# Transformer layer: dilated attention with convolution, then top-4 mixture of 32 experts

A Trainium2 kernel in raw Bass, and a series of changes to it. Each change is traced through the code, then its result is given.

The kernel gives each engine its own instruction stream in one block, and semaphores order every hand-over between the streams. The front part normalises `x`, projects it in high and low halves on the tensor engine, and runs eight attention heads beside a gated convolution, with Pool building the per-head score bias in the two slots of `bias_h`. After the output projection, routing picks four of 32 experts per token and writes token lists to DRAM. An expert loop then runs one job per expert and round: Pool gathers rows, SP streams weights through a ring of 12 slots, and the scalar, vector and Pool engines between them load, spread and apply the biases. Many expert buffers are placed by `overlay` on bytes that earlier tensors have used, so their first writes must come after the last use of those tensors.

## The inputs

The reference program's inputs, by name, type and shape:

~~~text
x: float32 [1, 512, 1024]
mix_norm_g: float32 [1, 1024]
w_in: float32 [1, 1024, 3072]
conv_w: float32 [1, 3, 512]
attn_out_norm_g: float32 [1, 512]
conv_out_norm_g: float32 [1, 512]
w_out: float32 [1, 1024, 1024]
ffn_norm_g: float32 [1, 1024]
w_router: float32 [1, 1024, 32]
b_router: float32 [1, 32]
w_gate_up: float32 [1, 32, 1024, 2048]
b_gate_up: float32 [1, 32, 2048]
w_down: float32 [1, 32, 1024, 1024]
b_down: float32 [1, 32, 1024]
final_norm_g: float32 [1024]
~~~

## The kernel

This version passes the check below. Parts that the changes do not touch are left out, as marked.

~~~python
from contextlib import ExitStack
import math
import concourse.bass as bass
from concourse import mybir
P = 128
F32 = mybir.dt.float32
F32R = mybir.dt.float32r
I32 = mybir.dt.int32
U32 = mybir.dt.uint32
ALU = mybir.AluOpType
ACT = mybir.ActivationFunctionType
AX = mybir.AxisListType
SEQ, D_MODEL = 512, 1024
TT = SEQ // P
KD = D_MODEL // P
HEADS, HEAD_DIM = 8, 64
AW = HEADS * HEAD_DIM
CW = D_MODEL - AW
NA, NC_ = AW // P, CW // P
BRANCHES = ((128, 1), (512, 4), (2048, 16))
E, TOPK = 32, 4
D_FF = D_MODEL
EPS = 1e-5
LIMIT, ALPHA = 7.0, 1.702
CHUNK = 2048
RAW_FRONT, SPLIT_FRONT = 4, 2
RAW = 12
GU_CHUNKS = D_MODEL // P
DN_CHUNKS = D_FF // (2 * P)
JOB = GU_CHUNKS + DN_CHUNKS
IN_FLIGHT = 3
BODY = 1
TURNS = BODY * JOB // RAW
FIRST = 2
TILE = 96
GROUP = 32
GROUPS = TILE // GROUP
QUARTER = D_MODEL // 4
COLS = P // GROUP
ROUNDS = -(-SEQ // TILE)
LIST = (ROUNDS + 1) * TILE
ROWS = E * LIST
NONE = 65535
MASKED = -1e30
def front_chunks():
    q, k, v, gb, gc, u = (AW // P * i for i in range(6))
    qk = [("qk", q + p, k + p) for p in range(NA)]
    conv = [("conv", gb, gc), ("conv", u, u + 1), ("conv", gb + 1, gc + 1),
            ("conv", u + 2, u + 3), ("conv", gb + 2, gc + 2), ("conv", gb + 3, gc + 3)]
    return [qk[0], ("v", v, v + 1), ("v", v + 2, v + 3), qk[1], conv[0], qk[2], conv[1], qk[3],
            conv[2], conv[3], conv[4], conv[5]]
CONV_TILES = [("gb", 0), ("gc", 0), ("u", 0), ("u", 1), ("gb", 1), ("gc", 1),
              ("u", 2), ("u", 3), ("gb", 2), ("gc", 2), ("gb", 3), ("gc", 3)]
CONV_DONE = [2, 5, 9, 11]
def build(nc, x, mix_norm_g, w_in, conv_w, attn_out_norm_g, conv_out_norm_g, w_out, ffn_norm_g,
          w_router, b_router, w_gate_up, b_gate_up, w_down, b_down, final_norm_g, out):
    chunks = front_chunks()
    N_IN = len(chunks)
    N_FRONT = N_IN + D_MODEL // (2 * P)
    tiles_of = [TT if c[0] == "v" else 2 for c in chunks]
    first_tile = [sum(tiles_of[:i]) for i in range(N_IN + 1)]
    xn_rows = nc.dram_tensor("xn_rows", (SEQ, D_MODEL), F32, kind="Internal").ap()
    lists = nc.dram_tensor("lists", (ROWS, 4), U32, kind="Internal").ap()
    sum_rows = nc.dram_tensor("sum_rows", (SEQ, D_MODEL), F32, kind="Internal").ap()
    ctx = ExitStack()
    def sb(name, shape, dt=F32):
        return ctx.enter_context(nc.sbuf_tensor(name, shape, dt))
    def sem(name):
        return ctx.enter_context(nc.semaphore(name))
    def overlay(offset, *tensors):
        with ExitStack() as c:
            if offset:
                c.enter_context(nc.sbuf_tensor(f"before_{tensors[0][0]}", [P, offset // 4], F32))
            got = [c.enter_context(nc.sbuf_tensor(n, s, d)) for n, s, d in tensors]
        return got if len(got) > 1 else got[0]
    with ctx:
        raw01 = sb("raw01", [P, RAW_FRONT, CHUNK])
        with ExitStack() as front_only:
            hi01 = front_only.enter_context(nc.sbuf_tensor("hi01", [P, SPLIT_FRONT, CHUNK], F32R))
            lo01 = front_only.enter_context(nc.sbuf_tensor("lo01", [P, SPLIT_FRONT, CHUNK], F32R))
# ... lines 81 to 103 left out
        K, W = 1024, 896
# ... lines 105 to 142 left out
        y_out, raw_c, raw_d = overlay(64 * K, ("y_out", [P, D_MODEL], F32), ("raw_c", [P, 2, CHUNK], F32),
                                      ("raw_d", [P, 1, CHUNK], F32))
        b_dn, b_row, b_gu, raw_a, raw_e = overlay(98 * K, ("b_dn", [P, 2 * D_FF], F32), ("b_row", [P, 2, QUARTER], F32),
                                     ("b_gu", [P, 2, QUARTER], F32), ("raw_a", [P, 2, CHUNK], F32),
                                     ("raw_e", [P, 1, CHUNK], F32))
        g_fin_row = overlay(92 * K, ("g_fin_row", [P, D_MODEL], F32))
        with ExitStack() as expert_banks:
            gu_bank = expert_banks.enter_context(nc.psum_tensor("gu_bank", [P, GROUPS, 512], F32))
        bank = [ctx.enter_context(nc.psum_tensor(f"bank{i}", [P, 512], F32)) for i in range(8)]
        x_loaded = [sem(f"x_loaded{t}") for t in range(TT)]
        x_again = sem("x_again")
        params_loaded = sem("params_loaded")
        g_mix_loaded = sem("g_mix_loaded")
        front_loaded = [sem(f"front_loaded{i}") for i in range(RAW_FRONT)]
        consts_made = sem("consts_made")
        bits_ready, bias_ready = sem("bits_ready"), sem("bias_ready")
        pool_step, dve_step, act_step = sem("pool_step"), sem("dve_step"), sem("act_step")
        ss_x_ready, var_x_ready, std_x_ready = sem("ss_x_ready"), sem("var_x_ready"), sem("std_x_ready")
        rstd_x_ready, x_scaled, ones_made = sem("rstd_x_ready"), sem("x_scaled"), sem("ones_made")
        xT_turned, xnT_hi_ready, xnT_lo_ready = sem("xT_turned"), sem("xnT_hi_ready"), sem("xnT_lo_ready")
        front_hi, front_lo, mix_half_used = sem("front_hi"), sem("front_lo"), sem("mix_half_used")
        first_loaded = [sem("first_loaded0"), sem("first_loaded1")]
        first_hi, first_lo = sem("first_hi"), sem("first_lo")
        sums_taken = sem("sums_taken")
        proj_ready, proj_hi_ready, proj_taken = sem("proj_ready"), sem("proj_hi_ready"), sem("proj_taken")
        scores_ready, scores_taken = sem("scores_ready"), sem("scores_taken")
        max_ready, exp_ready, probs_ready = sem("max_ready"), sem("exp_ready"), sem("probs_ready")
        probs_turned, pT_act_ready, pT_dve_ready = sem("probs_turned"), sem("pT_act_ready"), sem("pT_dve_ready")
        pair_ready, pair_taken = sem("pair_ready"), sem("pair_taken")
# ... lines 172 to 188 left out
        entry_made, entry_ready = sem("entry_made"), sem("entry_ready")
        extra_ready = sem("extra_ready")
        lists_emptied, lists_ready = sem("lists_emptied"), sem("lists_ready")
        b_gu_loaded, b_dn_loaded = sem("b_gu_loaded"), sem("b_dn_loaded")
        b_gu_spread, b_dn_spread = sem("b_gu_spread"), sem("b_dn_spread")
        w_loaded = [sem(f"w_loaded{i}") for i in range(RAW)]
        w_used = sem("w_used")
        gather_list_loaded, x_gathered = sem("gather_list_loaded"), sem("x_gathered")
        x_got_cleared = sem("x_got_cleared")
        got_turned, xT_ready = sem("got_turned"), sem("xT_ready")
        gu_taken, gate_clamped, lin_clamped = sem("gu_taken"), sem("gate_clamped"), sem("lin_clamped")
        sig_ready, lin_gated, act_ready = sem("sig_ready"), sem("lin_gated"), sem("act_ready")
        aT_ready, b_row_cleared = sem("aT_ready"), sem("b_row_cleared")
        y_taken, y_ready = sem("y_taken"), sem("y_ready")
        scatter_list_loaded, y_stored = sem("scatter_list_loaded"), sem("y_stored")
        g_fin_loaded = sem("g_fin_loaded")
        sum_loaded = [sem(f"sum_loaded{t}") for t in range(TT)]
        ss_f_ready, var_f_ready, std_f_ready = sem("ss_f_ready"), sem("var_f_ready"), sem("std_f_ready")
        rstd_f_ready, out_ready, out_stored = sem("rstd_f_ready"), sem("out_ready"), sem("out_stored")
        def raw_slot(m):
            for ring in (raw01, raw_a, raw_d, raw_b, raw_e, raw_c):
                if m < ring.shape[1]:
                    return ring[:, m, :]
                m -= ring.shape[1]
        def gu_chunk(n, i):
            return i if n == 0 else n * JOB - DN_CHUNKS + i
        def dn_chunk(n, i):
            return n * JOB + 2 * GU_CHUNKS + i
        def last_dn_chunk(i):
            return FIRST * JOB - DN_CHUNKS + i
        def later(first, b, step):
            return first if isinstance(b, int) and b == 0 else b * step + first
        assert BODY * JOB == TURNS * RAW
        def expert(j):
            return j % E if isinstance(j, int) else j & (E - 1)
        def round_(j):
            return j // E if isinstance(j, int) else j >> (E.bit_length() - 1)
        def fixed(eng, value):
            return value if isinstance(value, int) else eng.snap(eng.to_reg(value))
        def job_no(eng, n, b):
            return fixed(eng, later(n, b, BODY))
        def turns_of(eng, b):
            return [fixed(eng, later(16 * (turn + 1), b, 16 * TURNS)) for turn in range(TURNS + 2)]
        def is_split(i):
            return next(c[0] for n, c in enumerate(chunks) if i < first_tile[n + 1]) == "qk"
        def conv_tile(c):
            return [t for i in range(N_IN) if chunks[i][0] == "conv" for t in range(first_tile[i], first_tile[i + 1])][c]
        def splits_to(i):
            return sum(is_split(n) for n in range(i + 1))
        def front_loads(s):
            return 32 * (s // RAW_FRONT + (s % RAW_FRONT != 0))
        def first_half(ring, n):
            return ring[:, 0, :].rearrange("p (k two n) -> p k two n", k=KD, two=2)[:, :, n, :]
        def bodies(eng):
            eng.wait_ge(extra_ready, 1)
            extra = eng.value_load(extra_sb[0:1, 0:1], min_val=0, max_val=ROUNDS - 1)
            jobs = extra * E + (E - FIRST + BODY - 1)
            return eng.snap(jobs if BODY == 1 else (jobs * 171) >> 9)
        def wait_used(eng, s):
            if s < N_IN:
                eng.wait_ge(proj_ready, first_tile[s + 1])
            elif (s - N_IN) % 2 == 0:
                eng.wait_ge(mix_half_used, (s - N_IN) // 2 + 1)
            else:
                eng.wait_ge(mix_ready, 2 * TT * ((s - N_IN) // 2 + 1))
        block = ctx.enter_context(nc.Block())
        @block.sync
        def _(sp):
# ... lines 257 to 259 left out
            for s in range(N_FRONT):
# ... lines 261 to 264 left out
                for n in range(2):
# ... lines 266 to 269 left out
                    else:
                        c = 2 * (s - N_IN) + n
                        src, dst = w_out[0, c * P:(c + 1) * P, :], slot[:, n * D_MODEL:(n + 1) * D_MODEL]
                    sp.dma_start(dst, src).then_inc(first_loaded[n] if s == 0 else front_loaded[s % RAW_FRONT], 16)
            def load_gu(e, i, m, b, turns):
                wait_slot(m, b, turns)
                sp.dma_start(raw_slot(m % RAW), w_gate_up[0, e, i * P:(i + 1) * P, :]).then_inc(w_loaded[m % RAW], 16)
            def load_dn(e, i, m, b, turns):
                wait_slot(m, b, turns)
                sp.dma_start(raw_slot(m % RAW),
                             w_down[0, e].rearrange("(p i h) n -> i p (h n)", p=P, i=DN_CHUNKS)[i])\
                  .then_inc(w_loaded[m % RAW], 16)
# ... lines 282 to 303 left out
            def job(n, b=0):
                j, turns = job_no(sp, n, b), turns_of(sp, b)
                e, before_e = fixed(sp, expert(j)), fixed(sp, expert(j - 1))
                for i in range(GU_CHUNKS):
                    load_gu(e, i, gu_chunk(n, i), b, turns)
                for i in range(DN_CHUNKS):
                    load_dn(before_e, i, dn_chunk(n - 1, i), b, turns)
            for i in range(GU_CHUNKS):
                load_gu(0, i, i, 0, turns_of(sp, 0))
            job(1)
            count = bodies(sp)
            with sp.Fori(0, count) as b:
                for n in range(FIRST, FIRST + BODY):
                    job(n, b)
            turns = turns_of(sp, count)
            last_e = fixed(sp, expert(later(FIRST - 1, count, BODY)))
            for i in range(DN_CHUNKS):
                load_dn(last_e, i, last_dn_chunk(i), count, turns)
            sp.wait_ge(extra_ready, 1)
            sp.wait_ge(lists_ready, 16 * TT * TOPK)
            sp.dma_start(g_fin_row[:, :], final_norm_g.partition_broadcast(P)).then_inc(g_fin_loaded, 16)
            stored, used = (fixed(sp, later(FIRST * n, count, BODY * n)) for n in (16, JOB))
            sp.wait_ge(y_stored, stored)
            sp.wait_ge(w_used, used)
# ... lines 328 to 334 left out
        def _(pool):
            steps = 0
            def made(ins):
                nonlocal steps
                steps += 1
                ins.then_inc(pool_step, 1)
                pool.wait_ge(pool_step, steps)
            pool.memset(ones[:, :], 1.0).then_inc(ones_made, 1)
            pool.iota(diff[:, :], pattern=[[-1, W]], base=(TT - 1) * P, channel_multiplier=1).then_inc(consts_made, 1)
            pool.memset(ident[:, :], 0.0).then_inc(pool_step, 1)
            steps += 1
            pool.wait_ge(pool_step, steps)
            pool.affine_select(out=ident[:, :], in_=ident[:, :], compare_op=ALU.not_equal, fill=1.0, base=0,
                               pattern=[[-1, P]], channel_multiplier=1).then_inc(consts_made, 1)
            pool.memset(z_sb[:, :], 0.0).then_inc(consts_made, 1)
            half = [w // 2 for w, _ in BRANCHES]
            pool.wait_ge(bits_ready, 3)
# ... lines 352 to 359 left out
            made(pool.tensor_scalar(log_m[:, :], seen[:, :], 0.0, MASKED, ALU.is_equal, ALU.mult))
            for m in range(2, len(BRANCHES) + 1):
                made(pool.tensor_scalar(seen_b[:, :], seen[:, :], float(m), math.log(m) * inv,
                                        ALU.is_equal, ALU.mult))
                made(pool.tensor_tensor(log_m[:, :], log_m[:, :], seen_b[:, :], ALU.add))
            def bias(h):
                slope = 2.0 ** (-8.0 * (h + 1) / HEADS)
                if h >= 2:
                    pool.wait_ge(scores_taken, (h - 1) * TT)
                made(pool.tensor_scalar(bias_h[:, h % 2, :], absd[:, :], -slope * HEAD_DIM ** 0.5, None, ALU.mult))
                pool.tensor_tensor(bias_h[:, h % 2, :], bias_h[:, h % 2, :], log_m[:, :], ALU.add)\
                    .then_inc(bias_ready, 1)
            bias(0)
            per_p = [(g_merge[:, 0:NA], attn_out_norm_g[0].rearrange("(k p) -> p k", p=P)),
                     (g_merge[:, NA:KD], conv_out_norm_g[0].rearrange("(k p) -> p k", p=P)),
                     (g_ffn[:, :], ffn_norm_g[0].rearrange("(k p) -> p k", p=P)),
                     (conv_c[:, 0, :], conv_w[0, 0].rearrange("(k p) -> p k", p=P)),
                     (conv_c[:, 1, :], conv_w[0, 1].rearrange("(k p) -> p k", p=P)),
                     (conv_c[:, 2, :], conv_w[0, 2].rearrange("(k p) -> p k", p=P)),
                     (g_ffn_row[:, :], ffn_norm_g[0].partition_broadcast(P)),
                     (b_r[:, :], b_router[0].partition_broadcast(P)),
                     (w_r[:, :, :], w_router[0].rearrange("(k p) e -> p k e", p=P))]
            for dst, src in per_p:
                pool.dma_start(dst, src, allow_slow_non_contiguous=True).then_inc(params_loaded, 16)
            def convolve(c):
# ... lines 385 to 392 left out
                pool.wait_ge(conv_ready, c + 1)
            pool.wait_ge(params_loaded, 16 * 9)
            for h in range(1, HEADS):
                bias(h)
                if h == 5:
                    convolve(0)
            for c in range(1, NC_):
                convolve(c)
            pool.wait_ge(scores_ready, HEADS * TT)
            for t in range(TT):
                pool.dma_start(x1[:, t, :], x[0, t * P:(t + 1) * P, :]).then_inc(x_again, 16)
            pool.wait_ge(pair_ready, NA)
            pool.memset(b_row[:, :, :], 0.0).then_inc(b_row_cleared, 1)
            made(pool.memset(empty[:, :], NONE))
            pool.dma_start(lists.rearrange("(p r) c -> p (r c)", p=P), empty[:, :]).then_inc(lists_emptied, 16)
            pool.iota(iota_e[:, :], pattern=[[1, E]], base=0, channel_multiplier=0,
                      allow_small_or_imprecise_dtypes=True).then_inc(consts_made, 1)
            pool.iota(base_e[:, :], pattern=[[LIST, E]], base=0, channel_multiplier=0,
                      allow_small_or_imprecise_dtypes=True).then_inc(consts_made, 1)
            pool.iota(token[:, :], pattern=[[P, TT]], base=-NONE, channel_multiplier=1,
                      allow_small_or_imprecise_dtypes=True).then_inc(consts_made, 1)
            made(pool.memset(before[:, :], 1.0))
            pool.affine_select(out=before[:, :], in_=before[:, :], compare_op=ALU.is_gt, fill=0.0, base=0,
                               pattern=[[1, P]], channel_multiplier=-1).then_inc(consts_made, 1)
            made(pool.memset(entry[:, :, :], 0))
            pool.iota(entry[:, :, 0].bitcast(I32), pattern=[[P, TT], [0, TOPK]], base=0, channel_multiplier=1)\
# ... lines 419 to 427 left out
            def list_row(j):
                return fixed(pool, expert(j) * LIST + round_(j) * TILE)
            def load_list(dst, row, done):
                pool.dma_start(dst[0:TILE, :], lists[bass.ds(row, TILE), :]).then_inc(done, 16)
            def gather(j):
                row, lists_, turned = list_row(j), fixed(pool, j * 16 - 16), fixed(pool, j * 2)
                pool.wait_ge(x_gathered, j * 16 - 16)
                load_list(gather_list, row, gather_list_loaded)
# ... lines 436 to 439 left out
            def gather_rows():
                pool.indirect_dma_start(out=x_got[0:TILE, :], out_offset=None, in_=xn_rows,
                                        in_offset=bass.IndirectOffsetOnAxis(ap=gather_list[0:TILE, 0:1], axis=0),
                                        bounds_check=last_token, oob_is_err=False).then_inc(x_gathered, 16)
            def scatter(j, after):
                pool.wait_ge(y_ready, fixed(pool, j + 1))
                then = after()
                pool.wait_ge(x1_stored, 16 * TT)
# ... lines 448 to 453 left out
            def spread_dn():
                pool.partition_broadcast(b_dn[:, 0:D_FF], b_dn[0:1, 0:D_FF]).then_inc(b_dn_spread, 1)
            def load_scatter_list(j, row):
                if not (isinstance(j, int) and j == 0):
                    pool.wait_ge(y_stored, j * 16)
                load_list(scatter_list, row, scatter_list_loaded)
# ... lines 460 to 472 left out
            def job(n, b=0):
                j = job_no(pool, n, b)
                gather(j + 1)
                if n > 1:
                    dn_loads = scatter(j - 2, lambda: fixed(pool, j * 16))
                else:
                    dn_loads = j * 16
                pool.wait_ge(b_dn_loaded, dn_loads)
                row = list_row(j - 1)
                spread_dn()
                load_scatter_list(j - 1, row)
# ... lines 484 to 498 left out
        def _(act):
# ... lines 500 to 511 left out
            def split_front(s):
                act.wait_ge(front_loaded[s % RAW_FRONT], front_loads(s))
                if s >= SPLIT_FRONT:
                    wait_used(act, s - SPLIT_FRONT)
                act.activation(hi01[:, s % SPLIT_FRONT, :], raw01[:, s % RAW_FRONT, :], ACT.Copy)\
                   .then_inc(front_hi, 1)
            def split_first(n):
                act.wait_ge(first_loaded[n], 16)
                act.activation(first_half(hi01, n), first_half(raw01, n), ACT.Copy)\
                   .then_inc(first_hi if n == 0 else front_hi, 1)
            split_first(0)
            act.wait_ge(g_mix_loaded, 16)
# ... lines 524 to 529 left out
            def take(s, n):
                i, kind = first_tile[s] + n, chunks[s][0]
                if kind != "qk":
                    return
                act.wait_ge(proj_ready, i + 1)
                act.activation(qk_hi[:, chunks[s][1] % 2, n, :], bank[i % 2][:, :], ACT.Copy).then_inc(proj_hi_ready, 1)
# ... lines 536 to 540 left out
            def take_pair(p):
                act.wait_ge(pair_ready, p + 1)
                act.activation(merged[:, p, :], bank[6][:, :], ACT.Copy).then_inc(pair_taken, 1)
                act.wait_ge(pair_taken, p + 1)
                if p:
                    act.wait_ge(sq_attn_summed, p)
                act.activation(sq_sb[:, 0, :], merged[:, p, :], ACT.Square).then_inc(sq_attn_ready, 1)
            def square_conv(c):
                act.wait_ge(conv_ready, c + 1)
                if c:
                    act.wait_ge(sq_conv_summed, c)
                act.activation(sq_sb[:, 1, :], merged[:, NA + c, :], ACT.Square).then_inc(sq_conv_ready, 1)
            for h in range(HEADS):
# ... lines 554 to 558 left out
                for t in range(TT):
                    act.activation(probs[:, t, :], probs[:, t, :], ACT.Exp, bias=neg_max[:, h * TT + t:h * TT + t + 1],
                                   scale=HEAD_DIM ** -0.5, accum_out=den[:, h * TT + t:h * TT + t + 1])\
                       .then_inc(exp_ready, 1)
                take(s, 0)
                if h and h % 2 == 0:
                    take_pair(h // 2 - 1)
                for c in range(0, TT, 2):
                    act.wait_ge(probs_turned, h * TT + c + 1)
                    act.activation(pT[:, h % 2, c, :], bank[4][:, :], ACT.Copy).then_inc(pT_act_ready, 1)
                if h in (5, 7):
                    square_conv((h - 5) // 2)
            take(N_IN - 2, 1)
            take_pair(NA - 1)
            split_front(N_IN)
            square_conv(2)
            def load_bias_gu(j):
                if isinstance(j, int) and j == 0:
                    act.wait_ge(b_row_cleared, 1)
                else:
                    act.wait_ge(b_gu_spread, j)
                row = b_gate_up[0, bass.ds(fixed(act, expert(j)), 1), :]
                act.dma_start(b_row[0:P:GROUP, :, :], row.rearrange("o (two q n) -> (o q) two n", two=2, q=COLS))\
                   .then_inc(b_gu_loaded, 16)
            def load_bias_dn(j):
                if not (isinstance(j, int) and j == 0):
                    act.wait_ge(y_taken, j)
                act.dma_start(b_dn[0:1, 0:D_FF], b_down[0, bass.ds(fixed(act, expert(j)), 1), :])\
                   .then_inc(b_dn_loaded, 16)
            wait_used(act, N_IN - 1)
            act.wait_ge(params_loaded, 16 * 9)
            def split_merged(k):
                if k >= NA:
                    act.wait_ge(conv_ready, k - NA + 1)
                act.activation(mT_hi[:, k, :], merged[:, k, :], ACT.Copy, scale=g_merge[:, k:k + 1])\
                   .then_inc(mT_hi_ready, 1)
            act.wait_ge(pair_taken, NA)
            for k in range(NA):
                split_merged(k)
            split_front(N_IN + 1)
            square_conv(3)
            for k in range(NA, KD):
                split_merged(k)
            act.wait_ge(var_g_ready, 1)
            act.activation(std_g, std_g, ACT.Sqrt).then_inc(std_g_ready, 1)
            act.wait_ge(probs_turned, HEADS * TT)
            split_front(N_IN + 2)
            split_front(N_IN + 3)
            load_bias_gu(0)
            load_bias_dn(0)
            def square_x1(t):
                act.wait_ge(mix_taken, TT * 2 + 2 * t + 2)
                act.dma_start(sum_rows[t * P:(t + 1) * P, :], x1[:, t, :]).then_inc(x1_stored, 16)
                if t:
                    act.wait_ge(ss_1_ready, t)
                act.activation(sq_x1[:, :], x1[:, t, :], ACT.Square, accum_out=ss_1[:, t:t + 1])\
                   .then_inc(ss_1_ready, 1)
            def take_x1T(t):
                act.wait_ge(x1_turned, 2 * t + 1)
                act.activation(x1T[:, 0:TT, t * P:(t + 1) * P],
                               bank[2 * t][:, :].rearrange("p (k n) -> p k n", k=TT), ACT.Copy)\
                   .then_inc(x1T_act_ready, 1)
# ... lines 621 to 637 left out
            for t in range(TT):
                if t < 2:
                    act.wait_ge(xn_dve_ready, t + 1)
                else:
                    act.wait_ge(xn_pool_ready, t - 1)
                act.dma_start(xn_rows[t * P:(t + 1) * P, :], xn[:, t, :]).then_inc(xn_stored, 16)
            def turned(j, dst, bank_ready, ready):
                for g in range(2):
                    act.wait_ge(bank_ready, j * 2 + (g + 1))
                    act.activation(dst[:, g * TT:(g + 1) * TT, :].rearrange("p k n -> p (k n)"), bank[6 + g][:, 0:TT * TILE],
                                   ACT.Copy).then_inc(ready, 1)
            def sigmoid(j):
                act.wait_ge(gate_clamped, j + 1)
                if not (isinstance(j, int) and j == 0):
                    act.wait_ge(act_ready, j)
                act.activation(sig_in[:, :, :], gate_in[:, :, :], ACT.Sigmoid, scale=ALPHA).then_inc(sig_ready, 1)
            def scale_y(j):
                act.wait_ge(scatter_list_loaded, j * 16 + 16)
                act.wait_ge(y_taken, j + 1)
                act.activation(y_out[0:TILE, :], y_out[0:TILE, :], ACT.Copy,
                               scale=scatter_list[0:TILE, 1:2].bitcast(F32)).then_inc(y_ready, 1)
            turned(0, xT, got_turned, xT_ready)
            sigmoid(0)
            def job(n, b=0):
                j = job_no(act, n, b)
                load_bias_gu(j)
                if n > 1:
                    scale_y(j - 2)
                    load_bias_dn(j - 1)
                turned(j + 1, xT, got_turned, xT_ready)
                sigmoid(j)
# ... lines 669 to 671 left out
            with act.Fori(0, count) as b:
                for n in range(FIRST, FIRST + BODY):
                    job(n, b)
            end = fixed(act, later(FIRST, count, BODY))
# ... lines 676 to 688 left out
        def _(dve):
            steps = 0
            def did(ins):
                nonlocal steps
                steps += 1
                ins.then_inc(dve_step, 1)
                dve.wait_ge(dve_step, steps)
            dve.wait_ge(consts_made, 1)
            dve.tensor_scalar(step4[:, :], diff[:, :], BRANCHES[1][1] - 1, None, ALU.bitwise_and)\
               .then_inc(bits_ready, 1)
# ... lines 699 to 712 left out
            def split_front(s):
                dve.wait_ge(front_hi, s + 1)
                dve.wait_ge(front_loaded[s % RAW_FRONT], front_loads(s))
                if s >= SPLIT_FRONT:
                    wait_used(dve, s - SPLIT_FRONT)
                dve.tensor_tensor(lo01[:, s % SPLIT_FRONT, :], raw01[:, s % RAW_FRONT, :],
                                  hi01[:, s % SPLIT_FRONT, :], ALU.subtract).then_inc(front_lo, 1)
            def split_first(n):
                dve.wait_ge(first_loaded[n], 16)
                dve.wait_ge(first_hi if n == 0 else front_hi, 1)
                dve.tensor_tensor(first_half(lo01, n), first_half(raw01, n), first_half(hi01, n), ALU.subtract)\
                   .then_inc(first_lo if n == 0 else front_lo, 1)
            split_first(0)
            dve.wait_ge(g_mix_loaded, 16)
# ... lines 727 to 732 left out
            def take(s, n):
                i, kind = first_tile[s] + n, chunks[s][0]
                if kind == "conv":
# ... lines 736 to 738 left out
                    if ch and name != "u" or name == "u" and ch > 1:
                        dve.wait_ge(conv_ready, ch if name != "u" else ch - 1)
                    dve.wait_ge(proj_ready, i + 1)
                    dve.tensor_copy(dst, bank[i % 2][:, :]).then_inc(proj_taken, 1)
# ... lines 743 to 789 left out
            def split_merged(k):
                dve.wait_ge(mT_hi_ready, k + 1)
                dve.scalar_tensor_tensor(mT_lo[:, k, :], merged[:, k, :], g_merge[:, k:k + 1], mT_hi[:, k, :],
                                         ALU.mult, ALU.subtract).then_inc(mT_lo_ready, 1)
# ... lines 794 to 818 left out
            def add_conv(t):
                for n in range(2):
                    dve.wait_ge(mix_ready, 2 * TT + 2 * t + n + 1)
                    dve.wait_ge(mix_taken, 2 * TT)
                    dst = x1[:, t, n * 512:(n + 1) * 512]
                    dve.scalar_tensor_tensor(dst, bank[2 * t + n][:, :], rstd_g[:, 2 * t + 1:2 * t + 2], dst,
                                             ALU.mult, ALU.add).then_inc(mix_taken, 1)
            def take_x1T(t):
                dve.wait_ge(x1_turned, 2 * t + 2)
                dve.tensor_copy(x1T[:, TT:KD, t * P:(t + 1) * P],
                                bank[2 * t + 1][:, :].rearrange("p (k n) -> p k n", k=TT)).then_inc(x1T_dve_ready, 1)
            add_conv(0)
            add_conv(1)
            take_x1T(0)
            add_conv(2)
            take_x1T(1)
            add_conv(3)
            take_x1T(2)
            take_x1T(3)
            dve.wait_ge(ss_1_ready, TT)
            dve.tensor_scalar(std_1, ss_1, 1.0 / D_MODEL, EPS, ALU.mult, ALU.add).then_inc(var_1_ready, 1)
            dve.wait_ge(std_1_ready, 1)
            dve.reciprocal(rstd_1, std_1).then_inc(rstd_1_ready, 1)
            dve.wait_ge(rstd_1_ready, 1)
            dve.wait_ge(consts_made, 7)
            for t in range(TT):
                dve.wait_ge(router_ready, t + 1)
                did(dve.scalar_tensor_tensor(logits[:, t, :], bank[2 * t][:, 0:E], rstd_1[:, t:t + 1], b_r[:, :],
                                             ALU.mult, ALU.add))
                did(dve.max(top_v[:, t, :], logits[:, t, :]))
                did(dve.max_index(top_i[:, t, :], top_v[:, t, :], logits[:, t, :]))
                did(dve.tensor_copy(top_f[:, t, :], top_i[:, t, 0:TOPK]))
                did(dve.tensor_tensor(chosen[:, t, :, :], iota_e[:, :].unsqueeze(1).to_broadcast([P, TOPK, E]),
                                      top_f[:, t, :].unsqueeze(2).to_broadcast([P, TOPK, E]), ALU.is_equal))
                dve.tensor_reduce(mask[:, t, :], chosen[:, t, :, :].rearrange("p k e -> p e k"), AX.X, ALU.add)\
                   .then_inc(mask_ready, 1)
            dve.tensor_tensor(gexp[:, :, :], top_v[:, :, 0:TOPK], top_v[:, :, 0:1].to_broadcast([P, TT, TOPK]),
                              ALU.subtract).then_inc(gate_shift_ready, 1)
            def gain_xn(t):
                dve.wait_ge(xn_scaled, t + 1)
                dve.tensor_tensor(xn[:, t, :], xn[:, t, :], g_ffn_row[:, :], ALU.mult).then_inc(xn_dve_ready, 1)
# ... lines 860 to 896 left out
            dve.tensor_copy(extra_sb[:, :], cnt_f[:, 1:2]).then_inc(extra_ready, 1)
            def spread_gu():
                dve.stream_shuffle(b_gu[:, :, :], b_row[:, :, :], [0] * GROUP).then_inc(b_gu_spread, 1)
            def clamp(j, used):
                dve.wait_ge(b_gu_spread, j + 1)
                dve.wait_ge(w_used, used)
                if isinstance(j, int) and j == 0:
                    dve.wait_ge(xn_stored, 16 * TT)
                else:
                    dve.wait_ge(aT_ready, j)
                gate_b, lin_b = (b_gu[:, n, :].unsqueeze(1).to_broadcast([P, GROUPS, QUARTER]) for n in range(2))
                dve.tensor_tensor(gate_in[:, :, :], gu_bank[:, :, 0:QUARTER], gate_b, ALU.add)
                dve.tensor_tensor(lin_in[:, :, :], gu_bank[:, :, QUARTER:2 * QUARTER], lin_b, ALU.add)\
                   .then_inc(gu_taken, 1)
                dve.wait_ge(gu_taken, j + 1)
                dve.tensor_scalar(gate_in[:, :, :], gate_in[:, :, :], LIMIT, None, ALU.min).then_inc(gate_clamped, 1)
                dve.tensor_scalar(lin_in[:, :, :], lin_in[:, :, :], LIMIT, -LIMIT, ALU.min, ALU.max)\
                   .then_inc(lin_clamped, 1)
            def gate(j):
                dve.wait_ge(gate_clamped, j + 1)
                dve.wait_ge(lin_clamped, j + 1)
                dve.scalar_tensor_tensor(lin_in[:, :, :], lin_in[:, :, :], 1.0, gate_in[:, :, :],
                                         ALU.add, ALU.mult)\
                   .then_inc(lin_gated, 1)
                dve.wait_ge(lin_gated, j + 1)
                dve.wait_ge(sig_ready, j + 1)
                dve.tensor_tensor(lin_in[:, :, :], lin_in[:, :, :], sig_in[:, :, :], ALU.mult).then_inc(act_ready, 1)
            def turn_act(j, used):
                dve.wait_ge(act_ready, j + 1)
                if not (isinstance(j, int) and j == 0):
                    dve.wait_ge(w_used, used)
                dve.transpose(aT[:, :, :].rearrange("p k (r t) -> p k r t", r=GROUPS),
                              lin_in[:, :, :].rearrange("p r (f k) -> p k r f", k=KD)).then_inc(aT_ready, 1)
            def take_y(j, used):
                dve.wait_ge(b_dn_spread, j + 1)
                dve.wait_ge(w_used, used)
                if not (isinstance(j, int) and j == 0):
                    dve.wait_ge(y_stored, j * 16)
                places = [(bank[4], 0), (bank[4], QUARTER), (bank[5], 0)]
                dve.tensor_tensor(y_out[0:TILE, 0:512], bank[4][0:TILE, :], b_dn[0:TILE, 0:512], ALU.add)
                dve.tensor_tensor(y_out[0:TILE, 512:768], bank[5][0:TILE, 0:QUARTER],
                                  b_dn[0:TILE, 512:768], ALU.add)
                for g, (bank_, col) in enumerate(places):
                    ins = dve.tensor_tensor(y_out[g * GROUP:(g + 1) * GROUP, 768:1024], bank_[TILE:P, col:col + QUARTER],
                                            b_dn[TILE:P, 768:1024], ALU.add)
                ins.then_inc(y_taken, 1)
            dve.wait_ge(b_gu_loaded, 16)
            spread_gu()
            clamp(0, GU_CHUNKS)
            gate(0)
            turn_act(0, 0)
            def job(n, b=0):
                j = job_no(dve, n, b)
                gu_loads = fixed(dve, j * 16 + 16)
                dve.wait_ge(b_gu_loaded, gu_loads)
                done = fixed(dve, later(dn_chunk(n - 1, DN_CHUNKS - 1) + 1, b, BODY * JOB))
                spread_gu()
                clamp(j, later(gu_chunk(n, GU_CHUNKS - 1) + 1, b, BODY * JOB))
                gate(j)
                turn_act(j, done)
                take_y(j - 1, done)
            job(1)
            count = bodies(dve)
            with dve.Fori(0, count) as b:
                for n in range(FIRST, FIRST + BODY):
                    job(n, b)
            end = fixed(dve, later(FIRST, count, BODY))
            take_y(end - 1, later(FIRST * JOB, count, BODY * JOB))
            dve.wait_ge(g_fin_loaded, 16)
            for t in range(TT):
                dve.wait_ge(ss_f_ready, t + 1)
                dve.tensor_scalar(std_f[:, t:t + 1], ss_f[:, t:t + 1], 1.0 / D_MODEL, EPS, ALU.mult, ALU.add)\
                   .then_inc(var_f_ready, 1)
                dve.wait_ge(std_f_ready, t + 1)
# ... lines 971 to 976 left out
        def _(pe):
            def product(dst, a_hi, a_lo, b_hi, b_lo, start, stop):
                pe.matmul(dst, a_hi, b_hi, start=start, stop=False)
                pe.matmul(dst, a_hi, b_lo, start=False, stop=False)
                return pe.matmul(dst, a_lo, b_hi, start=False, stop=stop)
            for t in range(TT):
                if t == 0:
                    pe.wait_ge(consts_made, 2)
                pe.wait_ge(x_scaled, t + 1)
                for k in range(KD):
# ... lines 987 to 989 left out
            def project(s, n, first=0, last=KD):
# ... lines 991 to 999 left out
                for k in range(first, last):
                    if i == 0:
                        pe.wait_ge(xnT_lo_ready, k + 1)
                    if chunks[s][0] == "v":
                        cols = slice(n * P, (n + 1) * P)
                        ins = product(bank[i % 2][:, 0:2 * P], xnT_hi[:, k, cols], xnT_lo[:, k, cols],
                                      hi[:, k, :], lo[:, k, :], k == 0, k == KD - 1)
                    else:
                        cols = slice(n * P, (n + 1) * P)
                        ins = product(bank[i % 2][:, :], hi[:, k, cols], lo[:, k, cols],
# ... lines 1010 to 1027 left out
            def sum_squares(k, ready, number, summed):
                pe.wait_ge(ready, number)
                for t in range(TT):
                    ins = pe.matmul(bank[7][:, t * KD + k:t * KD + k + 1],
                                    sq_sb[:, 0 if k < NA else 1, t * P:(t + 1) * P], ones[:, 0:1], start=True, stop=True)
                ins.then_inc(summed, 1)
            pe.wait_ge(ones_made, 1)
            for h in range(HEADS):
# ... lines 1036 to 1049 left out
                for c in range(TT):
                    if c == 2:
                        project(s, 1, 0, KD // 2)
                    if h * TT + c >= 2:
                        pe.wait_ge(pT_act_ready if c % 2 == 0 else pT_dve_ready, (h * TT + c) // 2)
                    for t in range(TT):
                        ins = pe.transpose(bank[4 + c % 2][:, t * P:(t + 1) * P], probs[:, t, c * P:(c + 1) * P],
# ... lines 1057 to 1069 left out
            def turn_x1(t):
                pe.wait_ge(mix_taken, 2 * TT + 2 * t + 2)
                for g in range(2):
                    for k in range(TT):
                        ins = pe.transpose(bank[2 * t + g][:, k * P:(k + 1) * P],
                                           x1[:, t, (g * TT + k) * P:(g * TT + k + 1) * P], ident[:, :])
                    ins.then_inc(x1_turned, 1)
# ... lines 1077 to 1119 left out
            route(3)
            pe.wait_ge(consts_made, 7)
            for t in range(TT):
                pe.wait_ge(mask_ready, t + 1)
# ... lines 1124 to 1151 left out
            def transpose_got(j):
                pe.wait_ge(x_gathered, j * 16)
                turn(x_got, got_turned)
            def turn(src, done):
                for g in range(2):
                    for k in range(TT):
                        ins = pe.transpose(bank[6 + g][:, k * TILE:(k + 1) * TILE],
                                           src[0:TILE, (g * TT + k) * P:(g * TT + k + 1) * P],
                                           ident[0:TILE, 0:TILE])
                    ins.then_inc(done, 1)
            def gate_up(m, i, loads):
                pe.wait_ge(w_loaded[m % RAW], loads)
# ... lines 1164 to 1191 left out
            def job(n, b=0):
                j, turns = job_no(pe, n, b), turns_of(pe, b)
                pe.wait_ge(gu_taken, j)
                pe.wait_ge(xT_ready, j * 2 + 2)
                for i in range(GU_CHUNKS):
                    m = gu_chunk(n, i)
                    gate_up(m, i, turns[m // RAW])
                pe.wait_ge(aT_ready, j)
                transpose_got(j + 1)
                if n > 1:
                    pe.wait_ge(y_taken, j - 1)
                for i in range(DN_CHUNKS):
                    m = dn_chunk(n - 1, i)
                    down(m, i, turns[m // RAW])
# ... lines 1206 to 1211 left out
            pe.wait_ge(y_taken, end - 1)
            pe.wait_ge(aT_ready, end)
            for i in range(DN_CHUNKS):
                m = last_dn_chunk(i)
                down(m, i, turns[m // RAW])
_INS = ['x', 'mix_norm_g', 'w_in', 'conv_w', 'attn_out_norm_g', 'conv_out_norm_g', 'w_out', 'ffn_norm_g',
        'w_router', 'b_router', 'w_gate_up', 'b_gate_up', 'w_down', 'b_down', 'final_norm_g']
_OUTS = [((1, SEQ, D_MODEL), 'float32')]
def kernel(**inputs):
# ... lines 1221 to 1226 left out
    for name in _INS:
        a = _np.ascontiguousarray(inputs[name])
        arrays[f"in_{name}_dram"] = a
        args.append(nc.dram_tensor(f"in_{name}_dram", a.shape, _mybir.dt.from_np(a.dtype), kind="ExternalInput").ap())
    for i, (shape, dtype) in enumerate(_OUTS):
        dt = _mybir.dt.from_np(_np.dtype(dtype))
        args.append(nc.dram_tensor(f"out_{i}_dram", shape, dt, kind="ExternalOutput").ap())
# ... lines 1234 to 1237 left out
~~~

## The check

Each version is built for the chip and then run in the instruction-level simulator with its race detector on. The run must end, and the outputs must be finite and agree with the reference within bounds. A version can fail by a data race (a PSUM bank conflict among them), a semaphore race, a deadlock, NaN or inf, wrong values, a read of memory that it has not written, or a refusal by the build. The simulator fills memory that was never written with NaN and refuses most reads of bytes that still belong to an earlier tile.

## Change 1, to the kernel above

~~~diff
--- before.py
+++ after.py
@@ -945,16 +945,18 @@
             clamp(0, GU_CHUNKS)
             gate(0)
             turn_act(0, 0)
+            dve.wait_ge(b_gu_loaded, 32)
+            spread_gu()
             def job(n, b=0):
                 j = job_no(dve, n, b)
-                gu_loads = fixed(dve, j * 16 + 16)
-                dve.wait_ge(b_gu_loaded, gu_loads)
-                done = fixed(dve, later(dn_chunk(n - 1, DN_CHUNKS - 1) + 1, b, BODY * JOB))
-                spread_gu()
                 clamp(j, later(gu_chunk(n, GU_CHUNKS - 1) + 1, b, BODY * JOB))
                 gate(j)
+                done = fixed(dve, later(dn_chunk(n - 1, DN_CHUNKS - 1) + 1, b, BODY * JOB))
+                gu_loads = fixed(dve, j * 16 + 32)
                 turn_act(j, done)
+                dve.wait_ge(b_gu_loaded, gu_loads)
                 take_y(j - 1, done)
+                spread_gu()
             job(1)
             count = bodies(dve)
             with dve.Fori(0, count) as b:
~~~

The change moves `spread_gu()` from the start of each vector-engine job to its end, one job ahead, and raises the wait on `b_gu_loaded` by 16. Two things are to be checked: whether each `spread_gu()` overwrites `b_gu` only after `clamp` has read it, and whether `load_bias_gu` is issued often enough for `b_gu_loaded` to reach `j * 16 + 32` in every job.

Inside `clamp`, the two `tensor_tensor` instructions that read `b_gu` come before `dve.wait_ge(gu_taken, j + 1)`, and the second of them makes that increment. The moved `spread_gu()` follows on the same in-order queue, after `take_y`, and the one added before `job(1)` follows `clamp(0, GU_CHUNKS)` there. Every overwrite of `b_gu` therefore comes after its readers, and the first place holds.

`bodies` gives a `count` of 32 × extra + 30. With extra 0 the loop runs jobs 2 to 31. `load_bias_gu` is issued for 0 and once per job as `load_bias_gu(j)`, which makes 32 loads, and `b_gu_loaded` ends at 32 × 16 = 512. Job 31 now waits for 31 × 16 + 32 = 528, the load of a job 32 that is never run. Every further round adds 512 to both numbers, so the gap of 16 stays.

`take_y(30)` stands behind that wait, so `y_taken` stops at 30. `pe.wait_ge(y_taken, end - 1)` needs 31. `scale_y(30)` needs 31 too, so `y_ready` stops at 30, the last two scatters cannot start, and `sp.wait_ge(y_stored, stored)` holds at 480 of 512. No engine can move again.

Verdict: it deadlocks.

Result: the version deadlocked.

~~~text
DeadlockException: Deadlock detected!
simulate(): machine quiescent with 6 timeline(s) still parked — deadlock:
  The program has branches, so an instruction said to be still to come may never run.
  Core 0: DVE is stuck at I-1816 (EventSemaphore, just before kernel.py:936): b_gu_loaded (Sem187) is 512 and must be >= 528. Everything found on this core that adds to it has run; ACT I-1059 (DMACopy, kernel.py:581) is the last in program order.
  Core 0: ACT is stuck at I-1118 (Activation, kernel.py:657): y_taken (Sem217) is 30 and must be >= 31. DVE I-1826 (TensorTensor, kernel.py:940) adds 1 on each pass of its loop, and DVE is stuck in that loop at I-1816; 1 more instruction would add to it.
[cut]
~~~

## Change 2, to the kernel above

~~~diff
--- before.py
+++ after.py
@@ -840,7 +840,7 @@
             dve.wait_ge(std_1_ready, 1)
             dve.reciprocal(rstd_1, std_1).then_inc(rstd_1_ready, 1)
             dve.wait_ge(rstd_1_ready, 1)
-            dve.wait_ge(consts_made, 7)
+            dve.wait_ge(consts_made, 6)
             for t in range(TT):
                 dve.wait_ge(router_ready, t + 1)
                 did(dve.scalar_tensor_tensor(logits[:, t, :], bank[2 * t][:, 0:E], rstd_1[:, t:t + 1], b_r[:, :],
~~~

The change lowers the vector engine's wait on `consts_made` ahead of the routing loop from 7 to 6. Two things are to be checked: whether every constant that the vector engine reads after this wait is complete once `consts_made` reaches 6, and whether every reader of `before`, whose `affine_select` makes the seventh increment, is held behind a wait that covers it.

Pool makes the seven increments of `consts_made` in this order: `diff`, `ident`, `z_sb`, `iota_e`, `base_e`, `token`, and then the `affine_select` of `before`. The Trainium skill, GPSIMD Engine Reference, says that an instruction completes only when all eight cores are done with it, and that a core starts the next one after finishing its share of the last. A count of 6 therefore means that the first six are complete, and `before` cannot stand in for one of them. The routing loop's `chosen` reads `iota_e`, which is number 4. `base_e` and `token` are 5 and 6, so all three are covered.

`before` is a P by P triangle of ones and zeros, used to count across partitions. The Trainium skill, VectorE: DVE Perf Modes, says that the vector engine cannot reduce across partitions, so this is work for the tensor engine. That engine keeps its own `pe.wait_ge(consts_made, 7)` in front of its loop over `mask_ready`. The lowered wait sits on the vector queue alone and releases no reader of `before`.

Verdict: it passes the check.

Result: the version passed the check.

## Change 3, to the kernel above

~~~diff
--- before.py
+++ after.py
@@ -940,6 +940,7 @@
                     ins = dve.tensor_tensor(y_out[g * GROUP:(g + 1) * GROUP, 768:1024], bank_[TILE:P, col:col + QUARTER],
                                             b_dn[TILE:P, 768:1024], ALU.add)
                 ins.then_inc(y_taken, 1)
+            dve.memset(b_row[:, :, :], 0.0).then_inc(b_row_cleared, 1)
             dve.wait_ge(b_gu_loaded, 16)
             spread_gu()
             clamp(0, GU_CHUNKS)
~~~

The change adds a vector-engine `memset` of `b_row`, which increments `b_row_cleared`, just before the first wait on `b_gu_loaded`. Two things are to be checked: whether `act.wait_ge(b_row_cleared, 1)` covers every clear of `b_row` that must precede the DMA of `load_bias_gu(0)`, and whether the new `memset` is ordered against Pool's `memset` of the same bytes.

`load_bias_gu(0)` on the scalar engine holds `act.wait_ge(b_row_cleared, 1)`. Pool's `memset` already raises that semaphore to 1, so the DMA does not wait for the new clear. The new `memset` also stands in front of `dve.wait_ge(b_gu_loaded, 16)`, so it can zero biases that the DMA has brought in.

Pool's `memset` comes before the `iota` of `iota_e` on Pool's queue, and the vector engine has passed `dve.wait_ge(consts_made, 7)`. The two clears are therefore ordered.

What follows the new `memset` is `dve.wait_ge(b_gu_loaded, 16)` and then `spread_gu()`, whose `stream_shuffle` reads all of `b_row`. That wait counts a DMA. The new `memset` posts `b_row_cleared`, which the vector engine never waits on before the shuffle. The Trainium skill, VectorE: DVE Perf Modes, states that a read after a write on this same engine is not safe without a semaphore, because the next instruction can see stale data. The shuffle's read of `b_row` races with the `memset` just ahead of it. The printed lines put no wait between the DMA and the new clear either; a clash of those two would be a data race as well, and wiped biases would show only in the final outputs.

Verdict: it fails with a data race.

Result: the version failed with a data race.

~~~text
RaceCondition: Single-core race (core 0)
READ(b_row) without proper synchronization with prior op WRITE(b_row) which is DVE instruction #296, but this READ is only synchronized with DVE instructions through #294.
Prior Instruction I-1716 : DVE Memset out=[dt.float32@b_row_set:[[512, 128], [1, 512]]] mode=Const constant=0  update:S[b_row_cleared]++1
Current Instruction I-1718 : DVE StreamShuffle wait:S[b_gu_loaded]>=16 out=[dt.float32@b_gu_set:[[512, 128], [1, 512]]] in=[dt.float32@b_row_set:[[512, 128], [1, 512]]] mask=(0, 0, 0, 0, 0, 0, 0, 0, 0, 0, 0, 0, 0, 0, 0, 0, 0, 0, 0, 0, 0, 0, 0, 0, 0, 0, 0, 0, 0, 0, 0, 0)  update:S[b_gu_spread]++1
~~~

## Change 4, to the kernel above

~~~diff
--- before.py
+++ after.py
@@ -573,9 +573,7 @@
             split_front(N_IN)
             square_conv(2)
             def load_bias_gu(j):
-                if isinstance(j, int) and j == 0:
-                    act.wait_ge(b_row_cleared, 1)
-                else:
+                if not (isinstance(j, int) and j == 0):
                     act.wait_ge(b_gu_spread, j)
                 row = b_gate_up[0, bass.ds(fixed(act, expert(j)), 1), :]
                 act.dma_start(b_row[0:P:GROUP, :, :], row.rearrange("o (two q n) -> (o q) two n", two=2, q=COLS))\
~~~

The change removes the wait on `b_row_cleared` from `load_bias_gu(0)` and keeps Pool's `memset` of `b_row`, which still increments that semaphore. Two things are to be checked: whether the `stream_shuffle` in `spread_gu` is ordered behind that `memset` for all the partitions it reads, and whether the DMA into `b_row[0:P:GROUP, :, :]` is ordered behind it too.

Pool's `memset` of `b_row` precedes the `iota` instructions of `iota_e`, `base_e` and `token` and the `affine_select` of `before` on Pool's queue. The vector engine passes `dve.wait_ge(consts_made, 7)` long before `spread_gu()`, and that seventh increment comes from the `affine_select`. The shuffle is therefore ordered behind the `memset` for all 128 partitions.

The DMA is issued by the scalar engine. Its waits before `load_bias_gu(0)` include `params_loaded`, `conv_ready` at 4, `pair_taken` at 4, `var_g_ready` and `probs_turned` at 32. Of these, the one that reaches furthest along Pool's stream is `conv_ready` at 4, which belongs to `convolve(3)`. After that call Pool still waits for `scores_ready`, issues four DMAs into `x1`, waits for `pair_ready` at 4, and only then clears `b_row`. `pair_ready` frees Pool and the scalar engine alike, and orders neither behind the other.

The `memset` posts `b_row_cleared`, which nobody waits on now. The `memset` and the DMA both write partitions 0, 32, 64 and 96 of `b_row` in no fixed order. If the clear lands second, expert 0's gate and up biases become zero.

Verdict: it fails with a data race.

Result: the version failed with a data race.

~~~text
RaceCondition: Single-core race (core 0)
WRITE(b_row) without proper synchronization with prior op WRITE(b_row) which is Pool instruction #80, but this WRITE is only synchronized with Pool instructions through #75. The current op is SDMA packets on HWDGE queue of Activation (qActDynamicHW) engines 0,1,2,3 (#1 on engine 0).
Prior Instruction I-536 :  PL Memset wait:S[pair_ready]>=4 out=[dt.float32@b_row_set:[[512, 128], [1, 512]]] mode=Const constant=0  update:S[b_row_cleared]++1
Current Instruction I-967 : ACT DMACopy out=[dt.float32@b_row_set:[[16384, 4], [256, 2], [1, 256]]] in=[dt.float32@in_b_gate_up_dram_set:[[256, 4], [1024, 2], [1, 256]]] queue=qActDynamicHW mode=Copy oob_is_err=True cce_op=AluOpType.bypass single_packet=False ant_dge_precooked=False  update:S[b_gu_loaded]+=16
~~~
